# A change to a kernel

A Trainium2 kernel in Tile for eight cores. Each change is traced through the code before it is run; then its result is given, and at the end why.

## The inputs

From the reference program:

~~~python
D_MODEL = 2048
BATCH = 1
SEQ = 256
DEPTH = 1
GRID_W = 64
MEM_LEN = 256
EPS = 1e-6
NA_HEADS = 8
NA_HEAD_DIM = 128
NA_WIDTH = NA_HEADS * NA_HEAD_DIM
NA_ROWS_MAX = 8
NA_COLS = 16
MLA_HEADS = 8
MLA_Q_RANK = 512
MLA_KV_RANK = 256
MLA_NOPE_DIM = 128
MLA_ROPE_DIM = 64
MLA_V_DIM = 128
MLA_QK_DIM = MLA_NOPE_DIM + MLA_ROPE_DIM
MLA_WIDTH = MLA_HEADS * MLA_V_DIM
ROPE_THETA = 10000.0
Q_BLOCK = 128
D_MIX = NA_WIDTH + MLA_WIDTH
IN_WIDTH = 3 * NA_WIDTH + MLA_Q_RANK + MLA_KV_RANK + MLA_ROPE_DIM
X_HEADS = 4
X_HEAD_DIM = D_MODEL // X_HEADS
D_FF = ((8 * D_MODEL + 3 * 256 - 1) // (3 * 256)) * 256
kernel_name = "hybrid_natten_mla_encoder"
_drawn_inputs = setup_float32
def setup_float32(seed: int = 0) -> dict:
    key = jax.random.key(0)
    ks = jax.random.split(key, 24)
    def dense(k, shape, fan_in):
        return jax.random.normal(k, shape, jnp.float32) * (fan_in ** -0.5)
    def gain(k, shape):
        return 1.0 + 0.02 * jax.random.normal(k, shape, jnp.float32)
    L = DEPTH
    return {
        "x": jax.random.normal(ks[0], (BATCH, SEQ, D_MODEL), jnp.float32),
        "mem": jax.random.normal(ks[1], (BATCH, MEM_LEN, D_MODEL), jnp.float32),
        "ln_mix": gain(ks[2], (L, D_MODEL)),
        "w_in": dense(ks[3], (L, D_MODEL, IN_WIDTH), D_MODEL),
        "q_norm": gain(ks[4], (L, MLA_Q_RANK)),
        "kv_norm": gain(ks[5], (L, MLA_KV_RANK)),
        "w_uq": dense(ks[6], (L, MLA_Q_RANK, MLA_HEADS * MLA_QK_DIM), MLA_Q_RANK),
        "w_ukv": dense(ks[7], (L, MLA_KV_RANK, MLA_HEADS * (MLA_NOPE_DIM + MLA_V_DIM)), MLA_KV_RANK),
        "na_rpb": 0.1 * jax.random.normal(ks[8], (L, NA_HEADS, 2 * NA_ROWS_MAX - 1, 2 * NA_COLS - 1), jnp.float32),
        "na_out_norm": gain(ks[9], (L, NA_WIDTH)),
        "mla_out_norm": gain(ks[10], (L, MLA_WIDTH)),
        "w_out": dense(ks[11], (L, D_MIX, D_MODEL), D_MIX),
        "ln_mem": gain(ks[12], (L, D_MODEL)),
        "mem_norm": gain(ks[13], (L, D_MODEL)),
        "w_xq": dense(ks[14], (L, D_MODEL, D_MODEL), D_MODEL),
        "w_xk": dense(ks[15], (L, D_MODEL, D_MODEL), D_MODEL),
        "w_xv": dense(ks[16], (L, D_MODEL, D_MODEL), D_MODEL),
        "w_xo": dense(ks[17], (L, D_MODEL, D_MODEL), D_MODEL),
        "ln_ffn": gain(ks[18], (L, D_MODEL)),
        "w_gate": dense(ks[19], (L, D_MODEL, D_FF), D_MODEL),
        "w_up": dense(ks[20], (L, D_MODEL, D_FF), D_MODEL),
        "w_down": dense(ks[21], (L, D_FF, D_MODEL), D_FF),
        "final_norm": gain(ks[22], (D_MODEL,)),
    }
def setup_float32(seed=0):
    import zlib
    import numpy as np
    out = dict(_drawn_inputs(seed))
    spreads = {}
    factors = {'q_norm': 5.442,
     'kv_norm': 3.457,
     'na_out_norm': 5.333,
     'mla_out_norm': 5.487,
     'ln_mem': 8.0,
     'mem_norm': 8.0,
     'ln_ffn': 5.115,
     'final_norm': 2.828}
    for name, (base, spread) in spreads.items():
        noise = np.random.default_rng([zlib.crc32(name.encode()), seed]).standard_normal(out[name].shape)
        drawn = base * np.exp(spread * noise) if base else spread * noise
        out[name] = __import__('jax').numpy.asarray(drawn.astype(out[name].dtype))
    for name, factor in factors.items():
        out[name] = (out[name] * factor).astype(out[name].dtype)
    return out
def setup_inputs():
    return {k: jnp.asarray(v).astype(jnp.bfloat16) for k, v in setup_float32(0).items()}
~~~

## The kernel

This version passes the check below. Parts that the changes do not touch are left out, as marked.

~~~python
import numpy as np
from concourse import mybir, bass
from concourse.libnrt import PhysicalAddress, get_dma_mask_from_physical, logical_to_physical_core_id
F16 = mybir.dt.float16
F32 = mybir.dt.float32
BF = mybir.dt.bfloat16
AF = mybir.ActivationFunctionType
OP = mybir.AluOpType
AX = mybir.AxisListType
ALL = ("core_a", "core_b", "hbm")
EPS = 1e-6
def input_shard_spec():
    col = (None, None, ALL)
    return {
        "w_uq": col, "w_ukv": col, "w_out": col,
        "w_xq": col, "w_xk": col, "w_xv": col, "w_xo": col,
        "w_gate": col, "w_up": col, "w_down": (None, ALL, None),
        "na_rpb": (None, ALL, None, None),
        "na_out_norm": (None, ALL), "mla_out_norm": (None, ALL),
        "ln_mem": (None, ALL), "ln_ffn": (None, ALL),
    }
def _tables():
# ... lines 23 to 26 left out
    rope = np.concatenate([np.tile(cos, (4, 1)), np.tile(np.concatenate([sin, -sin], 0), (2, 1))], 1)
# ... lines 28 to 35 left out
    J = np.zeros((128, 128), np.float16)
# ... lines 37 to 49 left out
def _pack(d):
    off, o = {}, 0
    for k, v in d.items():
        off[k] = (o, v.shape[1])
        o += v.shape[1]
    return np.concatenate(list(d.values()), 1), off
def kernel(tc, ins, outs):
    nc = tc.nc
    V, A, T, S, Q = nc.vector, nc.scalar, nc.tensor, nc.sync, nc.gpsimd
# ... lines 59 to 64 left out
    G = [list(range(8))]
    W = {k: v[0] for k, v in ins.items() if k != "final_norm"}
    out = outs[0][0]
    SYNC = mybir.DependencyInfo(mybir.DependencyClass.Sync, mybir.DependencyReason.DATA)
    DEPTH = 4
    ET = mybir.EngineType
    ENG = {ET.PE, ET.Activation, ET.DVE, ET.Pool, ET.SP}
    with tc.sbuf_pool(name="perm", bufs=1) as PP, tc.psum_pool(name="ps", bufs=8) as PSP:
        def psum():
            return PSP.tile([128, 512], F32, name="psb", tag="psb")
        cur = [PP]
        def sb(shape, dt, name, tag=None):
            return cur[0].tile(shape, dt, name=name, tag=tag or name)
        c_all = sb([128, 8, 2, 256], F16, "c_all")
# ... lines 79 to 83 left out
        s_all = [sb([128, 256], F32, f"s_all{q}") for q in range(2)]
# ... lines 85 to 91 left out
        NS = 40
        with tc.collective(replica_groups=G, shared_outs=[t[:] for t in shared], sems=NS) as cc, tc.manual_schedule(engines=ENG):
            sems = list(cc.sems)
            def xch(dst, src, kind, pat):
                sem = sems.pop(0)
                inc = cc.remote_dma_broadcast_einops(dst, src, remote_sem=sem, **{kind: pat})
                cc.wait_inc(sem, inc, acquire=[dst])
            def xch_pair(dst, src):
                sem = sems.pop(0)
                inc = None
                for arm in tc.SwitchCoreId([ET.Pool], n=512):
                    first = arm.logical - arm.logical % 8
                    to = logical_to_physical_core_id(first + (arm.logical % 8 ^ 1), arm.node_id_4, trn_type="TRN2")
                    mask = get_dma_mask_from_physical(arm.pa.phys, to)
                    pa = PhysicalAddress.from_phys(to)
                    n = bin(mask).count("1")
                    assert inc in (None, n)
                    inc = n
                    cc.remote_dma(dst, src, remote_sem=sem, pid=pa.pnc, routing_id=pa.rid, dma_engine_mask=mask)
                cc.wait_inc(sem, inc, acquire=[dst])
            stream, depth = [], [DEPTH]
            def wload(dst, src):
                d = S.dma_start(out=dst, in_=src)
                if len(stream) >= depth[0]:
                    tc.add_manual_dep(d.ins, stream[-depth[0]].ins.name, SYNC, reason="bounded DMA queue")
                stream.append(d)
            def rows(ap):
                return ap.rearrange("(k p) c -> p k c", p=128)
            def wload_k(tile, src, step):
                v = rows(src)
                n = v.shape[1]
                for k in range(0, n, step):
                    wload(tile[:, k:k + step, :], v[:, k:k + step, :])
# ... lines 125 to 128 left out
            sel32 = sb([128, 128], F32, "sel32")
            def D(n):
                o, w = o16[n]
                return k16[:, o:o + w]
            w_out = sb([128, 16, 256], BF, "w_out")
# ... lines 134 to 141 left out
            kxT = sb([128, 2, 256], F16, "kxT")
            def rsqrt(dst, src, scale=1.0):
                n = dst.shape[0]
                A.activation(dst, src, AF.Ln, bias=epst[0:n, :], scale=scale)
                A.activation(dst, dst, AF.Exp, scale=-0.5)
            def rstd_bcast(parts, sel, name):
                ps = psum()
                n = 0
                for ssd in parts:
                    w = ssd.shape[1]
                    T.matmul(ps[:, n:n + w], k8[:, sel, :], ssd, start=True, stop=True)
                    n += w
                r = sb([128, n], F32, name)
                rsqrt(r[:], ps[:, 0:n])
                return r
            def softmax_a(srcs, names, scales):
                hs = []
                for ps, name, scale in zip(srcs, names, scales):
                    nm = sb([128, 1], F32, name + "nm")
                    V.reduce_max(nm[:], ps[:, 0:256], axis=AX.X, negate=True)
                    if scale is not None:
                        V.tensor_tensor(nm[:], nm[:], scale, op=OP.mult)
                    hs.append((sb([128, 256], F16, name + "p"), sb([128, 1], F32, name + "rs"), sb([128, 128], F16, name + "dg"), nm, name))
                for (p, rs, dg, nm, name), ps, scale in zip(hs, srcs, scales):
                    A.activation(p[:], ps[:, 0:256], AF.Exp, bias=nm[:], scale=1.0 if scale is None else scale, accum_out=rs[:])
                    V.reciprocal(rs[:], rs[:])
                    V.tensor_scalar(dg[:], id16[:], rs[:], None, op0=OP.mult)
                return [(p, dg, name) for p, rs, dg, nm, name in hs]
            def softmax_b(h):
                p, dg, name = h
                pt = psum()
                pT = sb([128, 2, 128], F16, name + "pT")
                for kt in range(2):
                    T.matmul(pt[:, kt * 128:(kt + 1) * 128], p[:, kt * 128:(kt + 1) * 128], dg[:], start=True, stop=True)
                V.tensor_copy(pT[:].rearrange("p a b -> p (a b)"), pt[:, 0:256])
                return pT
            def ssq_a(src, name):
                t = sb(list(src.shape), BF, "sq" + name)
                A.activation(t[:], src, AF.Square)
                return t
            def ssq_b(t, name, dst):
                shp = list(t.shape)
                ps = psum()
                w = shp[-1]
                if len(shp) == 3:
                    for c in range(shp[1]):
                        T.matmul(ps[0:1, 0:w], onesb[:], t[:, c, :], start=(c == 0), stop=(c == shp[1] - 1))
                else:
                    T.matmul(ps[0:1, 0:w], onesb[:], t[:], start=True, stop=True)
                r = sb([1, w], F32, "ssr" + name)
                cp = V.tensor_copy(r[:], ps[0:1, 0:w])
                xch(dst[:], r[:], "repeat", "R p t -> S (R p) t")
                return cp
            with tc.sbuf_pool(name="early", bufs=1) as EP, tc.sbuf_pool(name="early2", bufs=1) as EQ:
                cur[0] = EP
                w_c = EP.tile([128, 16, 128], BF, name="w_c")
                w_qkv = EP.tile([128, 3, 16, 128], BF, name="w_qkv")
                w_uq = EP.tile([128, 4, 192], BF, name="w_uq")
                w_ukv = EP.tile([128, 2, 256], BF, name="w_ukv")
                rope_t = EP.tile([128, 2, 256], F32, name="rope_t")
                brev = EP.tile([128, 2, 256], BF, name="brev")
                x_sb = EP.tile([128, 2, 2048], BF, name="x_sb", tag="xin")
                jk = u1_all[0][:].rearrange("p a b c -> p (a b c)").bitcast(BF)[:, 0:1024]
                grow = EP.tile([16, 128], BF, name="grow")
                grow2 = EP.tile([32, 128], BF, name="grow2")
                jk2 = u1_all[1][:].rearrange("p a b c -> p (a b c)").bitcast(BF)[:, 0:1024]
                w_xv = EQ.tile([128, 16, 256], BF, name="w_xv")
                warm = [w_xv[:].rearrange("p a b -> p (a b)")]
                ones32 = EP.tile([128, 128], F32, name="ones32")
                A.dma_start(out=id16[:], in_=t_id[:, :])
                for q in range(2):
                    for h in range(2):
                        wload(x_sb[:, q, h * 1024:(h + 1) * 1024], W["x"][q * 128:(q + 1) * 128, h * 1024:(h + 1) * 1024])
                        if q + h == 0:
                            S.dma_start(out=grow[:], in_=W["ln_mix"].rearrange("(k p) -> k p", p=128))
# ... lines 217 to 222 left out
                def warm_pe(n):
                    ps = psum()
                    for _ in range(n):
                        T.matmul(ps[:], warm[0][:, 0:128], warm[0][:, 0:512], start=True, stop=True)
                warm_pe(6)
                r0 = 0
                for n in ("mem_norm", "q_norm", "kv_norm", None, "na_out_norm", "mla_out_norm", "ln_mem", "ln_ffn"):
                    if n is None:
                        r0 += 2
                        continue
                    v = W[n].rearrange("(k p) -> k p", p=128)
                    Q.dma_start(out=grow2[r0:r0 + v.shape[0], :], in_=v)
                    r0 += v.shape[0]
                spid = S.partition_id()
                coff = 3072 + (spid - spid // 7) * 128 - (spid // 6) * 64
                coff = nc.s_assert_within(coff, 3072, 3776, skip_runtime_bounds_check_because="pid is in range(8)")
                wload_k(w_c, W["w_in"][:, bass.ds(coff, 128)], 4)
                S.dma_start(out=k8[:].rearrange("p a b -> p (a b)"), in_=t_s8[:, :])
                wload_k(w_qkv[:, 0], W["w_in"][:, bass.ds(spid * 128, 128)], 4)
                wload(w_uq[:], rows(W["w_uq"]))
                wload(w_ukv[:], rows(W["w_ukv"]))
                wload(rope_t[:].rearrange("p a b -> p (a b)"), t_rope[:, :])
                wk = rows(W["w_in"][:, bass.ds(spid * 128 + 1024, 128)])
                for k in (0, 4):
                    wload(w_qkv[:, 1, k:k + 4, :], wk[:, k:k + 4, :])
                def gains(src, n, dst):
                    ps = psum()
                    T.matmul(ps[:, 0:n], src[:], id16[0:n, 0:n], start=True, stop=True)
                    V.tensor_copy(dst, ps[:, 0:n])
                def transp(src, q, kg, goff, dst, na):
                    ps = psum()
                    for k in range(4):
                        T.matmul(ps[:, k * 128:(k + 1) * 128], src[:, q, (kg * 4 + k) * 128:(kg * 4 + k + 1) * 128], id16[:], start=True, stop=True)
                    nv = 4 - na
                    if nv:
                        V.tensor_tensor(dst[:, kg * 4:kg * 4 + nv, q * 128:(q + 1) * 128], ps[:, 0:nv * 128].rearrange("p (a b) -> p a b", a=nv),
                                        g32[:, goff + kg * 4:goff + kg * 4 + nv].unsqueeze(2).broadcast_to([128, nv, 128]), op=OP.mult)
                    for k in range(nv, 4):
                        kk = kg * 4 + k
                        A.activation(dst[:, kk, q * 128:(q + 1) * 128], ps[:, k * 128:(k + 1) * 128], AF.Copy, scale=g32[:, goff + kk:goff + kk + 1])
                o_flat = c_all[:].rearrange("p a b c -> p (a b c)").bitcast(BF)
                class Stats:
                    def __init__(self, src, name):
                        self.src, self.name = src, name
                        self.s4 = sb([128, 2, 2], F32, "s4" + name)
                        self.s2 = sb([128, 2], F32, "s2" + name)
                    def half(self, q, h, dve=False):
                        a, b = (jk, jk2) if self.name == "x" else (o_flat[:, 0:1024], o_flat[:, 2048:3072])
                        v = self.src[:, q, h * 1024:(h + 1) * 1024]
                        if dve:
                            V.scalar_tensor_tensor(b, v, 1.0, v, op0=OP.mult, op1=OP.mult, accum_out=self.s4[:, q, h:h + 1])
                        else:
                            A.activation(a, v, AF.Square, accum_out=self.s4[:, q, h:h + 1])
                    def sums(self):
                        V.tensor_tensor(self.s2[:], self.s4[:, :, 0], self.s4[:, :, 1], op=OP.add)
                        self.ds = EP.tile([128, 2, 128], F32, name="ds" + self.name, tag="ds")
                        for q in range(2):
                            V.tensor_scalar(self.ds[:, q, :], id32[:], self.s2[:, q:q + 1], None, op0=OP.mult)
                    def finish(self):
                        ps = psum()
                        T.matmul(ps[:, 0:256], ones32[:], self.ds[:].rearrange("p a b -> p (a b)"), start=True, stop=True)
                        self.row = EP.tile([128, 256], F32, name="Rr" + self.name)
                        rsqrt(self.row[:], ps[:, 0:256], 1.0 / 2048)
                        rsqrt(self.s2[:], self.s2[:], 1.0 / 2048)
                gains(grow, 16, g32[:, 0:16])
                xT = EQ.tile([128, 16, 256], F16, name="xT", tag="xT")
                stx = Stats(x_sb, "x")
                for q in range(2):
                    for kg in range(4):
                        transp(x_sb, q, kg, 0, xT, 4 if q == 1 and kg == 3 else 0)
                        if kg % 2 == 0:
                            stx.half(q, kg // 2)
                    if q == 0:
                        V.tensor_copy(id32[:], id16[:])
                gains(grow2, 32, g32[:, 16:48])
                stx.sums()
                gc = sb([128, 1], F32, "gc")
                vpid = V.partition_id()
                V.tensor_copy(gc[:], g32[:, bass.ds(vpid + 32, 1)])
                gna, gmla = g32[:, 40:41], g32[:, 41:42]
                warm_pe(5)
                psc = psum()
                for k in range(16):
                    T.matmul(psc[:, 0:256], w_c[:, k, :], xT[:, k, :], start=(k == 0), stop=(k == 15))
                    if k == 11:
                        stx.finish()
                c32 = sb([128, 256], F32, "c32")
                V.tensor_tensor(c32[:], psc[:, 0:256], stx.row[:], op=OP.mult)
                c_snd = sb([128, 2, 256], F16, "c_snd")
                A.activation(c_snd[:, 0, :], c32[:], AF.Copy, scale=gc[:])
                V.scalar_tensor_tensor(c_snd[:, 1, :], c32[:], gc[:], c_snd[:, 0, :], op0=OP.mult, op1=OP.subtract)
                sqc = ssq_a(c32[:], "c")
                xch(c_all[:], c_snd[:], "repeat", "R p h t -> S p R h t")
                qT = sb([128, 256], F16, "qT")
                kT = sb([128, 256], F16, "kT")
                vn = sb([128, 2, 128], F16, "vn")
                ps = psum()
                for k in range(8):
                    T.matmul(ps[:, 0:256], w_qkv[:, 0, k, :], xT[:, k, :], start=(k == 0), stop=False)
                ssr = ssq_b(sqc, "c", ssc)
                for k in range(8, 16):
                    T.matmul(ps[:, 0:256], w_qkv[:, 0, k, :], xT[:, k, :], start=False, stop=(k == 15))
                warm_pe(9)
                V.scalar_tensor_tensor(qT[:], ps[:, 0:256], 128 ** -0.5, stx.row[:], op0=OP.mult, op1=OP.mult)
                for k in (8, 12):
                    wload(w_qkv[:, 1, k:k + 4, :], wk[:, k:k + 4, :])
                    if k == 8:
                        tc.add_manual_dep(stream[-1].ins, ssr.ins.name, SYNC, reason="send first")
                S.dma_start(out=k16[:], in_=t16[:, :])
                for r in range(4):
                    S.dma_start(
                        out=brev[(r % 2) * 64:(r % 2) * 64 + 64, r // 2, :].rearrange("p (a b) -> p a b", a=4),
                        in_=bass.AP(ins["na_rpb"], 31 * (7 - r) - 48, [[1, 64], [31, 4], [1, 64]]))
                wload_k(w_qkv[:, 2], W["w_in"][:, bass.ds(spid * 128 + 2048, 128)], 4)
                mem_sb = EP.tile([128, 2, 2048], BF, name="mem_sb", tag="xin")
                for q in range(2):
                    for h in range(2):
                        wload(mem_sb[:, q, h * 1024:(h + 1) * 1024], W["mem"][q * 128:(q + 1) * 128, h * 1024:(h + 1) * 1024])
                xo = EP.tile([128, 2, 256], BF, name="xo")
                w_xk = EQ.tile([128, 16, 256], BF, name="w_xk")
                wload_k(w_xk, W["w_xk"], 4)
                wload_k(w_out, W["w_out"], 4)
                wload(xo[:], rows(W["x"][:, bass.ds(spid * 256, 256)]))
                wload_k(w_xv, W["w_xv"], 4)
                wload_k(w_xq, W["w_xq"], 4)
                wload_k(w_xo, W["w_xo"], 4)
                depth[0] = 3
                for h, n in ((0, "w_gate"), (1, "w_up")):
                    wload_k(wga[:, h], W[n][:, 0:256], 4)
                def attn_out(q, m, pT, vt, g):
                    ps = psum()
                    for kt in range(2):
                        T.matmul(ps[:, 0:128], vt[:, kt, :], pT[:, kt, :], start=(kt == 0), stop=(kt == 1))
                    y = sb([128, 128], F16, f"y{q}{m}")
                    V.tensor_scalar(y[:], ps[:, 0:128], g, None, op0=OP.mult)
                    xch(y_all[q][m][:], y[:], "repeat", "R p t -> S p R t")
                    return ssq_a(ps[:, 0:128], f"y{q}{m}")
                cos, sin = rope_t[:, 0, :], rope_t[:, 1, :]
                def rope(E, src, name):
                    t = sb([128, 256], F32, name + "t")
                    u = sb([128, 256], F32, name + "u")
                    E.tensor_tensor(t[64:128, :], src[64:128, 0:256], cos[64:128, :], op=OP.mult)
                    E.tensor_tensor(u[64:96, :], src[96:128, 0:256], sin[96:128, :], op=OP.mult)
                    E.tensor_tensor(u[96:128, :], src[64:96, 0:256], sin[64:96, :], op=OP.mult)
                    E.tensor_tensor(t[64:128, :], t[64:128, :], u[64:128, :], op=OP.add)
                    return t
                kr32 = sb([128, 256], F32, "kr32")
                Q.tensor_tensor(kr32[64:128, :], c_all[64:128, 6, 0, :], c_all[64:128, 6, 1, :], op=OP.add)
                krot = rope(Q, kr32, "kr")
                kr = sb([128, 2, 256], F16, "kr")
                Q.tensor_copy(kr[64:128, 0, :], krot[64:128, :])
                Q.tensor_tensor(kr[64:128, 1, :], krot[64:128, :], kr[64:128, 0, :], op=OP.subtract)
                def proj_T(w, k0, nk, c0, cn, p0=0):
                    ps = psum()
                    n = 0
                    for k in range(nk):
                        for h in range(2):
                            T.matmul(ps[p0:p0 + cn, 0:256], w[:, k, c0:c0 + cn], c_all[:, k0 + k, h, :], start=(n == 0), stop=(n == 2 * nk - 1))
                            n += 1
                    return ps
                psr = proj_T(w_uq, 0, 4, 128, 64, 64)
                Rkv = rstd_bcast([ssc[:]], 1, "Rkv")
                psq = proj_T(w_uq, 0, 4, 0, 128)
                psk = proj_T(w_ukv, 4, 2, 0, 128)
                ps = psum()
                for kt in range(2):
                    T.matmul(ps[:, 2 * kt:2 * kt + 2], ssc[:, kt * 128:(kt + 1) * 128], k8[:, 0:2, 0], start=True, stop=True)
                RC = sb([128, 2, 2], F32, "RC")
                kn = sb([128, 2, 256], F16, "kn")
# ... lines 392 to 394 left out
                qrot = rope(V, psr, "qr")
                A.activation(qr[64:128, 0, :], qrot[64:128, :], AF.Copy)
                A.activation(qn[:, 0, :], psq[:, 0:256], AF.Copy)
                V.tensor_tensor(kn32[:], psk[:, 0:256], Rkv[:], op=OP.mult)
                V.tensor_tensor(qr[64:128, 1, :], qrot[64:128, :], qr[64:128, 0, :], op=OP.subtract)
                A.activation(kn[:, 0, :], kn32[:], AF.Copy)
                V.tensor_tensor(qn[:, 1, :], psq[:, 0:256], qn[:, 0, :], op=OP.subtract)
                V.tensor_tensor(kn[:, 1, :], kn32[:], kn[:, 0, :], op=OP.subtract)
                rsqrt(RC[:].rearrange("p a b -> p (a b)"), ps[:, 0:4])
                V.tensor_scalar(RC[:, :, 0], RC[:, :, 0], 192 ** -0.5, None, op0=OP.mult)
                ps = psum()
                vm = sb([128, 2, 128], F16, "vm")
                for kt in range(2):
                    n = 0
                    for k in range(2):
                        for h in range(2):
                            T.matmul(ps[:, kt * 128:(kt + 1) * 128], c_all[:, 4 + k, h, kt * 128:(kt + 1) * 128], w_ukv[:, k, 128:256], start=(n == 0), stop=(n == 3))
                            n += 1
                for kt in range(2):
                    A.activation(vm[:, kt, :], ps[:, kt * 128:(kt + 1) * 128], AF.Copy, scale=RC[:, kt, 1:2])
                msk = sb([128, 2, 256], BF, "msk")
                for q in range(2):
                    Q.tensor_tensor(msk[:, q, :], brev[:, q, :], D("mask"), op=OP.add)
                psm = []
                for q in range(2):
# ... lines 420 to 424 left out
                    for n, (l, r) in enumerate(mm):
                        T.matmul(ps[:, 0:256], l, r, start=(n == 0), stop=(n == len(mm) - 1))
                    psm.append(ps)
                memT = EQ.tile([128, 16, 256], F16, name="memT")
                stm = Stats(mem_sb, "m")
                def mem_T(n):
                    transp(mem_sb, n // 4, n % 4, 16, memT, 2)
                hml = softmax_a(psm, ["ml0", "ml1"], [RC[:, 0, 0:1], RC[:, 1, 0:1]])
                ps = psum()
                for k in range(16):
                    T.matmul(ps[:, 0:256], w_qkv[:, 1, k, :], xT[:, k, :], start=(k == 0), stop=(k == 15))
                V.tensor_tensor(kT[:], ps[:, 0:256], stx.row[:], op=OP.mult)
                pTm = [softmax_b(hml[q]) for q in range(2)]
                sqml = [attn_out(q, 1, pTm[q], vm, gmla) for q in range(2)]
                psn = []
                for q in range(2):
                    ps = psum()
                    T.matmul(ps[:, 0:256], qT[:, q * 128:(q + 1) * 128], kT[:], start=True, stop=False)
                    T.matmul(ps[:, 0:256], D("J"), msk[:, q, :], start=False, stop=True)
                    psn.append(ps)
                for q in range(2):
                    ssq_b(sqml[q], f"y{q}1", ssy[q][1])
                hna = softmax_a(psn, ["na0", "na1"], [None, None])
                for n in range(2):
                    mem_T(n)
                stm.half(0, 0)
                ps = psum()
                for q in range(2):
                    for k in range(16):
                        T.matmul(ps[:, q * 128:(q + 1) * 128], xT[:, k, q * 128:(q + 1) * 128], w_qkv[:, 2, k, :], start=(k == 0), stop=(k == 15))
                for q in range(2):
                    A.activation(vn[:, q, :], ps[:, q * 128:(q + 1) * 128], AF.Copy, scale=stx.s2[:, q:q + 1])
                pT = [softmax_b(hna[q]) for q in range(2)]
                sqna = [attn_out(q, 0, pT[q], vn, gna) for q in range(2)]
                for n in range(2, 5):
                    mem_T(n)
                for q in range(2):
                    ssq_b(sqna[q], f"y{q}0", ssy[q][0])
                for n in range(5, 8):
                    mem_T(n)
                stm.half(1, 0)
                stm.half(0, 1, True)
                stm.half(1, 1, True)
                stm.sums()
                V.tensor_copy(sel32[:], D("selsum"))
                pst = psum()
                for ct in range(2):
                    for q in range(2):
                        T.matmul(pst[:, ct * 256 + q * 128:ct * 256 + (q + 1) * 128], xo[:, q, ct * 128:(ct + 1) * 128], id16[:], start=True, stop=True)
                V.tensor_copy(xTo[:].rearrange("p a b -> p (a b)"), pst[:])
                cur[0] = PP
                def bc(r):
                    return r.unsqueeze(1).broadcast_to([128, 2, 128])
                def v2(ap):
                    return ap.rearrange("p (a b) -> p a b", a=2)
                x1 = [sb([128, 2, 128], F32, f"x1{q}") for q in range(2)]
                x2 = [sb([128, 2, 128], F32, f"x2{q}") for q in range(2)]
                def send_norm(xt, goff, dst, q, nm):
                    u = sb([128, 2, 128], F16, f"u{nm}{q}")
                    V.tensor_tensor(u[:], xt[:], g32[:, goff:goff + 2].unsqueeze(2).broadcast_to([128, 2, 128]), op=OP.mult)
                    xch(dst[:], u[:], "repeat", "R p c t -> S p R c t")
                    return ssq_a(xt[:], f"{nm}{q}")
                def out_mm(q, m):
                    ps = psum()
                    for ct in range(2):
                        for r in range(8):
                            T.matmul(ps[:, ct * 128:(ct + 1) * 128], w_out[:, m * 8 + r, ct * 128:(ct + 1) * 128],
                                     y_all[q][m][:, r, :], start=(r == 0), stop=(r == 7))
                    return ps
                def xk_mm(dt):
                    ps = psum()
                    for k in range(16):
                        T.matmul(ps[:, 0:256], w_xk[:, k, dt * 128:(dt + 1) * 128], memT[:, k, :], start=(k == 0), stop=(k == 15))
                    return ps
                vx = PP.tile([128, 2, 256], F16, name="vx")
                def xv(kt):
                    ps = psum()
                    for k in range(16):
                        T.matmul(ps[:, 0:256], memT[:, k, kt * 128:(kt + 1) * 128], w_xv[:, k, :], start=(k == 0), stop=(k == 15))
                    A.activation(vx[:, kt, :], ps[:, 0:256], AF.Copy, scale=stm.s2[:, kt:kt + 1])
                def kx_mm(dt):
                    ps = xk_mm(dt)
                    if dt == 0:
                        stm.finish()
                    V.scalar_tensor_tensor(kxT[:, dt, :], ps[:, 0:256], 512 ** -0.5, stm.row[:], op0=OP.mult, op1=OP.mult)
                def kx_mm(dt):
                    ps = xk_mm(dt)
                    if dt == 0:
                        stm.finish()
                    V.scalar_tensor_tensor(kxT[:, dt, :], ps[:, 0:256], 512 ** -0.5, stm.row[:], op0=OP.mult, op1=OP.mult)
                t1 = []
                for q in range(2):
                    ps = out_mm(q, 1)
                    Ry = rstd_bcast([ssy[q][1][:]], 2, f"Rm{q}")
                    t = sb([128, 2, 128], F32, f"t1{q}")
                    V.tensor_tensor(t[:], v2(ps[:, 0:256]), bc(Ry[:]), op=OP.mult)
                    V.tensor_tensor(t[:], t[:], xTo[:, :, q * 128:(q + 1) * 128], op=OP.add)
                    t1.append(t)
                hn = []
                for q in range(2):
                    Ry = rstd_bcast([ssy[q][0][:]], 2, f"Rn{q}")
                    hn.append((out_mm(q, 0), Ry))
                sqa = []
                for q in range(2):
                    ps, Ry = hn[q]
                    t2 = sb([128, 2, 128], F32, f"t2{q}", tag="t2")
                    V.tensor_tensor(t2[:], v2(ps[:, 0:256]), bc(Ry[:]), op=OP.mult)
                    V.tensor_tensor(x1[q][:], t1[q][:], t2[:], op=OP.add)
                    sqa.append(send_norm(x1[q], 42, u1_all[q], q, "a"))
                kx_mm(0)
                for q in range(2):
                    ssq_b(sqa[q], f"a{q}", ss1[q])
                kx_mm(1)
                xv(0)
                def xq(q):
                    R1 = rstd_bcast([ss1[q][:]], 3, f"R1{q}")
                    ps = psum()
                    for dt in range(2):
                        for k in range(16):
                            T.matmul(ps[:, dt * 128:(dt + 1) * 128], w_xq[:, k, dt * 128:(dt + 1) * 128], u1_all[q][:, k // 2, k % 2, :], start=(k == 0), stop=(k == 15))
                    qx = sb([128, 2, 128], F16, f"qx{q}")
                    V.tensor_tensor(qx[:], v2(ps[:, 0:256]), bc(R1[:]), op=OP.mult)
                    ps = psum()
                    for dt in range(2):
                        T.matmul(ps[:, 0:256], qx[:, dt, :], kxT[:, dt, :], start=(dt == 0), stop=(dt == 1))
                    sx = sb([128, 256], F32, f"sx{q}")
                    A.activation(sx[:], ps[:, 0:256], AF.Copy)
                    xch_pair(s_all[q][:], sx[:])
                    return sx
                sxs = [xq(q) for q in range(2)]
                xv(1)
            with tc.sbuf_pool(name="late", bufs=1, reuse_waits="tile") as LP:
                wgb = LP.tile([128, 2, 16, 448], BF, name="wgb")
                w_d = LP.tile([128, 5, 2048], BF, name="w_d")
                w_d5 = LP.tile([128, 2, 512], BF, name="w_d5")
                for k in range(0, 16, 2):
                    for h, n in ((0, "w_gate"), (1, "w_up")):
                        wload(wgb[:, h, k:k + 2, :], rows(W[n][:, 256:704])[:, k:k + 2, :])
                wload(gfin[:], bass.AP(ins["final_norm"], 0, [[256, 8], [0, 16], [1, 256]]))
                for f in range(5):
                    for h in range(2):
                        wload(w_d[:, f, h * 1024:(h + 1) * 1024], W["w_down"][f * 128:(f + 1) * 128, h * 1024:(h + 1) * 1024])
                wd5 = W["w_down"][640:704, :].rearrange("p (a b c) -> p b a c", a=2, b=2)
                for h in range(2):
                    wload(w_d5[64 * h:64 * h + 64, :, :], wd5[:, h])
                for q in range(2):
                    V.tensor_tensor(s_all[q][:], sxs[q][:], s_all[q][:], op=OP.add)
                    (h,) = softmax_a([s_all[q]], [f"xa{q}"], [None])
                    pT = softmax_b(h)
                    ps = psum()
                    for c in range(2):
                        for kt in range(2):
                            T.matmul(ps[:, c * 128:(c + 1) * 128], vx[:, kt, c * 128:(c + 1) * 128], pT[:, kt, :], start=(kt == 0), stop=(kt == 1))
                    o_s = sb([128, 2, 128], F16, f"o_s{q}")
                    V.tensor_copy(o_s[:], v2(ps[:, 0:256]))
                    xch(o_all[q], o_s[:], "repeat", "R p c t -> S p R c t")
                warm[0] = w_out[:].rearrange("p a b -> p (a b)")
                warm_pe(6)
                sqb = []
                for q in range(2):
                    ps = psum()
                    for ct in range(2):
                        for d in range(16):
                            T.matmul(ps[:, ct * 128:(ct + 1) * 128], w_xo[:, d, ct * 128:(ct + 1) * 128], o_all[q][:, d // 2, d % 2, :], start=(d == 0), stop=(d == 15))
                    V.tensor_tensor(x2[q][:], v2(ps[:, 0:256]), x1[q][:], op=OP.add)
                    sq = send_norm(x2[q], 44, u2_all[q], q, "b")
# ... lines 591 to 594 left out
                def gate_up(q):
                    R2 = []
                    def act(gp, up, np, nt, dsts):
# ... lines 598 to 601 left out
                        rb = R2[0][0:np, :].unsqueeze(1).broadcast_to([np, nt, 128])
                        rbu = rb if up[1] == 0 else R2[0][up[1]:up[1] + np, :].unsqueeze(1).broadcast_to([np, nt, 128])
                        V.tensor_tensor(g_, gp, rb, op=OP.mult)
                        A.activation(e_, g_, AF.Exp, scale=-1.0)
                        V.tensor_tensor(u_, up[0], rbu, op=OP.mult)
                        Q.tensor_tensor(u_, g_, u_, op=OP.mult)
                        A.activation(e_, e_, AF.Copy, bias=1.0)
                        V.reciprocal(e_, e_)
                        for d in dsts:
                            V.tensor_tensor(d, u_, e_, op=OP.mult)
                    def mm(ps, col, w, m0, mw, p0=0):
                        for k in range(16):
                            T.matmul(ps[p0:p0 + mw, col * 128:(col + 1) * 128], w[:, k, m0:m0 + mw], u2_all[q][:, k // 2, k % 2, :], start=(k == 0), stop=(k == 15))
                    def v3(ap):
                        return ap.rearrange("p (a b) -> p a b", b=128)
                    for gi in range(2):
                        ps = psum()
                        w, o = (wga, 0) if gi == 0 else (wgb, 0)
                        for h in range(2):
                            for m in range(2):
                                mm(ps, h * 2 + m, w[:, h], o + m * 128, 128)
                        if gi == 0:
                            R2.append(rstd_bcast([ss2[q][:]], 3, f"R2{q}"))
                        act(v3(ps[:, 0:256]), (v3(ps[:, 256:512]), 0), 128, 2, [aT[q][:, gi * 2:gi * 2 + 2, :]])
                    ps = psum()
# ... lines 627 to 633 left out
                    act(v3(ps[0:64, 0:128]), (v3(ps[64:128, 0:128]), 64), 64, 1, [aT[q][0:64, 5:6, :], aT[q][64:128, 5:6, :]])
                def down(q, half, mid=None):
                    pp = [psum(), psum()]
                    last = q == 1 and half == 1
                    h0 = half * 1024
                    for i in range(2):
                        n = half * 2 + i
                        for f in range(5):
                            T.matmul(pp[i][:], aT[q][:, f, :], w_d[:, f, n * 512:(n + 1) * 512], start=(f == 0), stop=False)
                        if last:
                            T.matmul(pp[i][:], aT[q][64 * i:64 * i + 64, 5, :], w_d5[64 * i:64 * i + 64, half, :], start=False, stop=True)
                            if i == 0:
                                A.activation(part[q][:, h0:h0 + 512], pp[0][:], AF.Copy)
                                if mid is not None:
                                    mid()
                    if last:
                        V.tensor_copy(part[q][:, h0 + 512:h0 + 768], pp[1][:, 0:256])
                        A.activation(part[q][:, h0 + 768:h0 + 1024], pp[1][:, 256:512], AF.Copy)
                    else:
                        for i in range(2):
# ... lines 654 to 670 left out
                def final_b(q, h):
                    x3, ss3 = h
                    ps = psum()
                    T.matmul(ps[:, 0:1], sel32[:], ss3[:], start=True, stop=True)
                    rsqrt(ss3[:], ps[:, 0:1])
                    fo = sb([128, 256], BF, f"fo{q}")
                    V.scalar_tensor_tensor(fo[:], x3[:], ss3[:], gfin[:], op0=OP.mult, op1=OP.mult)
                    xch(f_all[q], fo[:], "repeat", "R p n -> S p R n")
                    ov = out[q * 128:(q + 1) * 128, :].rearrange("(r p) (j n) -> j p r n", r=8, j=8)
                    for j in range(8):
                        (A if q == 1 and j % 2 else S).dma_start(out=ov[j], in_=f_all[q][16 * j:16 * j + 16, :, :])
# ... lines 682 to 698 left out
~~~

## The check

Each version is built for the chip and then run in the instruction-level simulator with its race detector on. The run must end, and the outputs must be finite and agree with the reference within bounds. A version can fail by a data race, a semaphore race, a deadlock, NaN or inf, wrong values, a read of memory that it has not written, or a refusal by the build. The simulator fills memory that was never written with NaN and refuses most reads of bytes that still belong to an earlier tile. Tile gives a tile its slot at its first write; tiles of one tag take their slots in the order in which the code first writes them, while other ready work may be reordered; a deadlock over slots is found when the kernel is built. The race detector takes semaphore waits and drains, with what follows from them, as order. Queue order serves between TensorE's matmuls and transposes, except in the row-tile case below; on another engine it does not order a compute instruction's write after an earlier compute instruction's read, whatever the distance. It also counts as data races, when nothing orders them, two engines on one PSUM bank and 32-partition quadrant, reads included; two matmuls from different row tiles of one tiling mode into one bank and quadrant; and two Pool instructions in which different Q7 cores both read or both write the same 16 partitions, the cores being counted from each operand's start partition. A wait on an engine's compute instruction covers its earlier compute instructions. Most reads of SBUF or PSUM bytes last written under another tensor's name are refused, padding included.

## Change 1, to the kernel above

~~~diff
--- before.py
+++ after.py
@@ -340,9 +340,9 @@
                         wload(mem_sb[:, q, h * 1024:(h + 1) * 1024], W["mem"][q * 128:(q + 1) * 128, h * 1024:(h + 1) * 1024])
                 xo = EP.tile([128, 2, 256], BF, name="xo")
                 w_xk = EQ.tile([128, 16, 256], BF, name="w_xk")
+                wload(xo[:], rows(W["x"][:, bass.ds(spid * 256, 256)]))
+                wload_k(w_out, W["w_out"], 4)
                 wload_k(w_xk, W["w_xk"], 4)
-                wload_k(w_out, W["w_out"], 4)
-                wload(xo[:], rows(W["x"][:, bass.ds(spid * 256, 256)]))
                 wload_k(w_xv, W["w_xv"], 4)
                 wload_k(w_xq, W["w_xq"], 4)
                 wload_k(w_xo, W["w_xo"], 4)
@@ -433,8 +433,15 @@
                 ps = psum()
                 for k in range(16):
                     T.matmul(ps[:, 0:256], w_qkv[:, 1, k, :], xT[:, k, :], start=(k == 0), stop=(k == 15))
-                V.tensor_tensor(kT[:], ps[:, 0:256], stx.row[:], op=OP.mult)
+                psk2 = ps
+                psv = psum()
+                def v_proj(q):
+                    for k in range(16):
+                        T.matmul(psv[:, q * 128:(q + 1) * 128], xT[:, k, q * 128:(q + 1) * 128], w_qkv[:, 2, k, :], start=(k == 0), stop=(k == 15))
                 pTm = [softmax_b(hml[q]) for q in range(2)]
+                V.tensor_tensor(kT[:], psk2[:, 0:256], stx.row[:], op=OP.mult)
+                v_proj(0)
+                A.activation(vn[:, 0, :], psv[:, 0:128], AF.Copy, scale=stx.s2[:, 0:1])
                 sqml = [attn_out(q, 1, pTm[q], vm, gmla) for q in range(2)]
                 psn = []
                 for q in range(2):
@@ -442,36 +449,24 @@
                     T.matmul(ps[:, 0:256], qT[:, q * 128:(q + 1) * 128], kT[:], start=True, stop=False)
                     T.matmul(ps[:, 0:256], D("J"), msk[:, q, :], start=False, stop=True)
                     psn.append(ps)
+                v_proj(1)
+                hna = softmax_a(psn, ["na0", "na1"], [None, None])
+                A.activation(vn[:, 1, :], psv[:, 128:256], AF.Copy, scale=stx.s2[:, 1:2])
                 for q in range(2):
                     ssq_b(sqml[q], f"y{q}1", ssy[q][1])
-                hna = softmax_a(psn, ["na0", "na1"], [None, None])
-                for n in range(2):
+                pT = [softmax_b(hna[q]) for q in range(2)]
+                for n in range(1):
                     mem_T(n)
-                stm.half(0, 0)
-                ps = psum()
-                for q in range(2):
-                    for k in range(16):
-                        T.matmul(ps[:, q * 128:(q + 1) * 128], xT[:, k, q * 128:(q + 1) * 128], w_qkv[:, 2, k, :], start=(k == 0), stop=(k == 15))
-                for q in range(2):
-                    A.activation(vn[:, q, :], ps[:, q * 128:(q + 1) * 128], AF.Copy, scale=stx.s2[:, q:q + 1])
-                pT = [softmax_b(hna[q]) for q in range(2)]
                 sqna = [attn_out(q, 0, pT[q], vn, gna) for q in range(2)]
-                for n in range(2, 5):
-                    mem_T(n)
                 for q in range(2):
                     ssq_b(sqna[q], f"y{q}0", ssy[q][0])
-                for n in range(5, 8):
-                    mem_T(n)
-                stm.half(1, 0)
-                stm.half(0, 1, True)
-                stm.half(1, 1, True)
-                stm.sums()
-                V.tensor_copy(sel32[:], D("selsum"))
                 pst = psum()
                 for ct in range(2):
                     for q in range(2):
                         T.matmul(pst[:, ct * 256 + q * 128:ct * 256 + (q + 1) * 128], xo[:, q, ct * 128:(ct + 1) * 128], id16[:], start=True, stop=True)
                 V.tensor_copy(xTo[:].rearrange("p a b -> p (a b)"), pst[:])
+                for n in range(1, 4):
+                    mem_T(n)
                 cur[0] = PP
                 def bc(r):
                     return r.unsqueeze(1).broadcast_to([128, 2, 128])
@@ -497,20 +492,14 @@
                         T.matmul(ps[:, 0:256], w_xk[:, k, dt * 128:(dt + 1) * 128], memT[:, k, :], start=(k == 0), stop=(k == 15))
                     return ps
                 vx = PP.tile([128, 2, 256], F16, name="vx")
-                def xv(kt):
+                def xv_mm(kt):
                     ps = psum()
                     for k in range(16):
                         T.matmul(ps[:, 0:256], memT[:, k, kt * 128:(kt + 1) * 128], w_xv[:, k, :], start=(k == 0), stop=(k == 15))
+                    return ps
+                def xv_evac(kt, ps):
                     A.activation(vx[:, kt, :], ps[:, 0:256], AF.Copy, scale=stm.s2[:, kt:kt + 1])
-                def kx_mm(dt):
-                    ps = xk_mm(dt)
-                    if dt == 0:
-                        stm.finish()
-                    V.scalar_tensor_tensor(kxT[:, dt, :], ps[:, 0:256], 512 ** -0.5, stm.row[:], op0=OP.mult, op1=OP.mult)
-                def kx_mm(dt):
-                    ps = xk_mm(dt)
-                    if dt == 0:
-                        stm.finish()
+                def kx_evac(dt, ps):
                     V.scalar_tensor_tensor(kxT[:, dt, :], ps[:, 0:256], 512 ** -0.5, stm.row[:], op0=OP.mult, op1=OP.mult)
                 t1 = []
                 for q in range(2):
@@ -520,6 +509,8 @@
                     V.tensor_tensor(t[:], v2(ps[:, 0:256]), bc(Ry[:]), op=OP.mult)
                     V.tensor_tensor(t[:], t[:], xTo[:, :, q * 128:(q + 1) * 128], op=OP.add)
                     t1.append(t)
+                for n in range(4, 6):
+                    mem_T(n)
                 hn = []
                 for q in range(2):
                     Ry = rstd_bcast([ssy[q][0][:]], 2, f"Rn{q}")
@@ -531,11 +522,22 @@
                     V.tensor_tensor(t2[:], v2(ps[:, 0:256]), bc(Ry[:]), op=OP.mult)
                     V.tensor_tensor(x1[q][:], t1[q][:], t2[:], op=OP.add)
                     sqa.append(send_norm(x1[q], 42, u1_all[q], q, "a"))
-                kx_mm(0)
+                for n in range(6, 8):
+                    mem_T(n)
                 for q in range(2):
                     ssq_b(sqa[q], f"a{q}", ss1[q])
-                kx_mm(1)
-                xv(0)
+                psx = [xk_mm(0)]
+                stm.half(0, 0)
+                stm.half(0, 1, True)
+                stm.half(1, 0)
+                stm.half(1, 1, True)
+                stm.sums()
+                V.tensor_copy(sel32[:], D("selsum"))
+                psx.append(xk_mm(1))
+                stm.finish()
+                for dt in range(2):
+                    kx_evac(dt, psx[dt])
+                xv_evac(0, xv_mm(0))
                 def xq(q):
                     R1 = rstd_bcast([ss1[q][:]], 3, f"R1{q}")
                     ps = psum()
@@ -552,7 +554,7 @@
                     xch_pair(s_all[q][:], sx[:])
                     return sx
                 sxs = [xq(q) for q in range(2)]
-                xv(1)
+                psx = xv_mm(1)
             with tc.sbuf_pool(name="late", bufs=1, reuse_waits="tile") as LP:
                 wgb = LP.tile([128, 2, 16, 448], BF, name="wgb")
                 w_d = LP.tile([128, 5, 2048], BF, name="w_d")
@@ -567,17 +569,28 @@
                 wd5 = W["w_down"][640:704, :].rearrange("p (a b c) -> p b a c", a=2, b=2)
                 for h in range(2):
                     wload(w_d5[64 * h:64 * h + 64, :, :], wd5[:, h])
-                for q in range(2):
+                def sx_add(q):
                     V.tensor_tensor(s_all[q][:], sxs[q][:], s_all[q][:], op=OP.add)
-                    (h,) = softmax_a([s_all[q]], [f"xa{q}"], [None])
+                def xout(q, h):
                     pT = softmax_b(h)
                     ps = psum()
                     for c in range(2):
                         for kt in range(2):
                             T.matmul(ps[:, c * 128:(c + 1) * 128], vx[:, kt, c * 128:(c + 1) * 128], pT[:, kt, :], start=(kt == 0), stop=(kt == 1))
+                    return ps
+                def osend(q, ps):
                     o_s = sb([128, 2, 128], F16, f"o_s{q}")
                     V.tensor_copy(o_s[:], v2(ps[:, 0:256]))
                     xch(o_all[q], o_s[:], "repeat", "R p c t -> S p R c t")
+                sx_add(0)
+                (ha,) = softmax_a([s_all[0]], ["xa0"], [None])
+                xv_evac(1, psx)
+                sx_add(1)
+                (hb,) = softmax_a([s_all[1]], ["xa1"], [None])
+                pa = xout(0, ha)
+                osend(0, pa)
+                pb = xout(1, hb)
+                osend(1, pb)
                 warm[0] = w_out[:].rearrange("p a b -> p (a b)")
                 warm_pe(6)
                 sqb = []
~~~

### Trace

1. The hunks in order.
 - Load order: `xo`, `w_out`, `w_xk` replaces `w_xk`, `w_out`, `xo`. Same tiles, same `wload` chain on the SP queue.
 - kT and v: `psk2` keeps the k bank. `psv` is one PSUM tile (tag `psb`) written by `v_proj(0)` and `v_proj(1)`. The kT evacuation moves behind `softmax_b`.
 - NA part: `vn[:, q]` evacuations split; `hna`, `pT`, `mem_T(0)` reordered; the four `stm.half` calls, `stm.sums()` and `sel32` leave; `pst`/`xTo` come earlier; `mem_T(1..3)` follow.
 - Helpers: `xv` becomes `xv_mm`/`xv_evac`; both copies of `kx_mm` become `kx_evac`.
 - `mem_T(4..5)` after `t1`; `mem_T(6..7)` after both `send_norm(..., "a")`.
 - After `ssq_b(sqa[q], ...)`: `xk_mm(0)`, the four halves, `sums`, `sel32`, `xk_mm(1)`, `finish`, the evacuations.
 - `psx = xv_mm(1)` stays inside the early pools; `xv_evac(1, psx)` moves into the late pool.
 - Late softmax: split into `sx_add`, `xout`, `osend`.

2. Loads. Does any SP load now wait for something behind it? `xo` (EP), `w_out` (perm) and `w_xk` (EQ) are separate tags with fresh slots. Each of these `wload`s waits for the one `depth[0]` back. First readers `pst`, `out_mm` and `xk_mm` all trace after the loads. Closed by `if len(stream) >= depth[0]`.

3. `psv`. `v_proj(0)` runs k = 0, 7, 15 into columns 0:128 with start at k=0 and stop at k=15. ScalarE then reads `psv[:, 0:128]`. `v_proj(1)` writes columns 128:256 of the same bank. Could TensorE and ScalarE collide, or could the second start spoil the first? Both accesses are to one tensor in one bank, which Tile serialises. The start clears bits, not data, and group 0 is complete. ScalarE's `vn[:, 0]` waits only for `v_proj(0)` and `stx.s2`, written by `stx.finish()` much earlier, so no cycle appears.

4. PSUM slots. As an upper bound there: `psm` two, `psk2`, `psv`, `pt` two: six of `bufs=8`. Then `attn_out` needs one at a time; `psm` was freed by the two exps before `softmax_b`. Later `hn` two, plus `Ry` banks that free on their Ln, plus one transp bank. In the tail `psx` is held over at most one `pt` and one `ps` bank: three. No tile waits for a reader queued behind its own writer.

5. `kT`. `V.tensor_tensor(kT[:], psk2...)` precedes the `psn` matmuls in the text and reads `stx.row`. VectorE reaches it after the two `softmax_b` copies, whose matmuls follow the k projection on TensorE without needing kT. Order holds.

6. mem path. n=0, 1..3, 4..5, 6..7 covers q = n//4 in {0,1} and kg = n%4 in 0..3, each once. `xk_mm(0)` traces after `mem_T(7)`. `stm.s4` gets all four entries before `stm.sums()`, then `stm.finish()` writes `stm.row` and rescales `stm.s2` before `kx_evac` and `xv_evac(0)`. Values are complete. `sel32` is still set before `final_b`.

7. The junk output of the halves. For name "m", `half` writes `o_flat[:, 0:1024]` on ScalarE and `o_flat[:, 2048:3072]` on VectorE, with `o_flat = c_all[:]...bitcast(BF)`. Who else writes `c_all` late? `osend` does `xch(o_all[q], o_s[:], ...)`. The definition of `o_all` falls in lines left out. The printed evidence for aliasing is the name `o_flat` for a flat view of `c_all`, `o_all[q]` passed without `[:]`, and sizes: `c_all` is 8*2*256 F16 and two `o_all[q]` of 8*2*128 F16 fill it exactly. Any such split meets at least one of the junk ranges.

8. What ordered those writes before the change? VectorE's `stm.sums()` waited for ScalarE's halves and stood on VectorE's queue before `V.tensor_tensor(u[:], xt[:], ...)` in `send_norm`. `sums` and that `u` are separate VectorE instructions, but the two ScalarE halves are waited for by completion, and a wait on a VectorE instruction covers its earlier ones. So a core's `u1` broadcast carried the fact that its junk writes were finished. Every peer needs all eight `u1` parts for `xq`, so every peer's `osend` came later.

9. After the change, take core C = 0 and peer X = 4, whose pair partner is 5. C's last broadcasts before `o_all` are `xch(dst[:], u[:])` to `u1_all` and `ssq_b(sqa[q], ...)` to `ss1[q]`. The four halves stand after them on ScalarE and VectorE. Does C send X anything later that X needs before its `osend(0)`? `xq` waits for `u1_all[q]` and `ss1[q]`, then `xch_pair` goes to `arm.logical % 8 ^ 1`. X waits for core 5 only; core 5 waits for `u1`, `ss1` and its own halves. C's `sx`, which does follow C's halves through `kxT`, goes to core 1 alone. So X can reach `osend(0)` with no event from C after `ss1[1]`.

10. Could something else make X wait? X's `cc.wait_inc` calls are per received tensor, and none between `ss1` and `o_all` comes from C. C's own wait on the `o_all` semaphore protects C's reads of `o_all`, not the arrival of the remote write against C's earlier junk writes. One `tc.collective` opens at the top, so a readiness signal at its start would precede the halves. The printed lines show no later signal per transfer. C's `stm.half(0, 0)`, `(1, 0)` on ScalarE and `(0, 1)`, `(1, 1)` on VectorE are therefore unordered with six peers' writes. If a junk write came late it would also spoil the attention output, but the missing order is there on every schedule.

11. `xv_evac(1, psx)`. `scale=stm.s2[:, 1:2]` is read after the `with` of `EP` has closed; `stm` was made with `cur[0] = EP`, before `cur[0] = PP`. Do late tiles overwrite those bytes? `wgb`, `w_d` and `w_d5` take 28672 + 20480 + 2048 = 51200 bytes. The printed EP tiles before `stm.s2` sum to roughly 52 KB, so overlap depends on the layout, and the printed lines do not tell how a read after a pool's close is treated. This is a second hazard, less firmly decided than step 9.

12. Late softmax. `sx_add(1)` on VectorE waits for the partner's second `sx`, sent in the partner's `xq(1)`, which depends on nothing in this block. `vx[:, 1]` is written before `xout(0, ha)`. `osend(0)` precedes `osend(1)` on all cores, so semaphores are popped in the same order as before.

13. Weighing. Arithmetic, banks and slots close. Moving `stm.half` behind the `u1` and `ss1` sends takes away the only order between a core's junk writes into `c_all` and unpaired peers' remote writes of `o_all`. That fault is present on every schedule, given the alias in step 7. The read of `stm.s2` after its pool closed is second and might be met at the build. The forecast is a data race on the `c_all` bytes.

Verdict before the run: it fails with a data race (chance of passing: 17 in 100).

### Result

The version failed with a data race.

~~~text
concourse.bass_interp.WorkerRaceCondition: Worker process crashed during simulation: 1 (exit code 1), 2 (exit code 1), 3 (exit code 1), 4 (exit code 1), 5 (exit code 1), 6 (exit code 1), 7 (exit code 1)
Worker 1 raised bass_rust.RaceCondition: Multi-core race on c_all_100: prior op issued by core 0, current op issued by core 2 (detected on core 0)
WRITE(c_all_100) without proper synchronization with prior op WRITE(c_all_100) which is core 0 Activation instruction #62, but this WRITE is only synchronized with core 0 Activation instructions through #56.
Prior Instruction I-883 : ACT Activation wait:S[Activation_88]>=60 out=[dt.bfloat16@c_all_100_set:[[4096, 128], [1, 1024]], dt.float32@s4m_488_set+2:[[4, 128], [1, 1]]] in=[dt.bfloat16@mem_sb_359_set+2048:[[4096, 128], [1, 1024]], 0, 1, 0] func=ActivationFunctionType.Square  update:S[Activation_88]++1 layer=timed_kernel
Current Instruction I-2137 :  PL RemoteDMABroadcastHostgenTriggerAnt wait:S[DVE_88]>=100 out=[dt.float16@c_all_100_set:[[4096, 128], [1, 2048]]] in=[dt.float16@o_s0_2135_set:[[256, 128], [1, 256]]] contiguous_bytes=512 remote_sem=117 remote_sem_name=collective_16_88 local_sem_update=SyncUpdate(sync_type='semaphore', id=161, ant_name='DMAHOSTGEN1_88', update_mode='sem-add-imm', update_value=16, update_reg=None) src_stride_d=0 src_stride_i=262144 src_stride_j=0 dst_stride_s=512 dst_stride_i=262144 dst_stride_j=0 dim_i=128 dim_j=1 dst_shared=False cce=0 cce_dtype=0 replica_group_size=8 port_peer_ [cut]
Prior Instruction Traceback:
File "kernel.py", line 532, in kernel
stm.half(1, 0)
File "kernel.py", line 275, in half
A.activation(a, v, AF.Square, accum_out=self.s4[:, q, h:h + 1])
Current Instruction Traceback:
File "kernel.py", line 591, in kernel
~~~

## Trying a fix

Steps 7 to 9 found it: core 0's ACT #62, `stm.half(1, 0)`, against core 2's `o_s0` broadcast into `c_all_100`, ordered only through #56. The junk needs local bytes: `w_c`, dead after `psc`, holds both ranges. Step 11's `stm.s2`, read after its pool closes, moves to `PP`.

~~~diff
--- before.py
+++ after.py
@@ -266,7 +266,7 @@
                         self.src, self.name = src, name
                         self.s4 = sb([128, 2, 2], F32, "s4" + name)
-                        self.s2 = sb([128, 2], F32, "s2" + name)
+                        self.s2 = PP.tile([128, 2], F32, name="st2" + name, tag="st2" + name)
                     def half(self, q, h, dve=False):
-                        a, b = (jk, jk2) if self.name == "x" else (o_flat[:, 0:1024], o_flat[:, 2048:3072])
+                        a, b = (jk, jk2) if self.name == "x" else [w_c[:, i:i + 8, :].rearrange("p a b -> p (a b)") for i in (0, 8)]
                         v = self.src[:, q, h * 1024:(h + 1) * 1024]
                         if dve:
~~~

No peer writes `w_c`; each engine gets 8 * 128 = 1024 BF16 elements of it, disjoint, and Tile orders them after the `psc` matmuls. Late loads that reuse the bytes wait for the halves, which need nothing from those loads. The two `s2` tiles only change pools, a few bytes that stay allocated later. The remaining risk is another race on buffers in left-out lines, reached only after `o_s0`; it weighs little. Chance of passing: 83 in 100.

The patched version passed the check.

The run confirms that the patched version passes the check; it was not run on a chip. The patch cures the race, because the junk writes no longer touch bytes that a peer pushes into, and it keeps the late halves. It gives up the earlier release of `w_c`: late loads that reuse its bytes wait for the halves. Calling it dead after `psc` rests on the printed lines. The `s2` hunk was not tested alone, so its need is unproven.

## Why change 1 failed

A remote write needs synchronization with an earlier write of the same bytes; that rule comes from the message. Before the change `stm.sums()` waited for ScalarE's halves and stood on VectorE's queue ahead of the `u` product, so each `u1` broadcast vouched for them. Change 1 puts the halves behind the `u1` and `ss1` sends, and core 0's later `sx` goes to core 1 alone, so nothing that core 2 waits for before its `o_s0` broadcast follows core 0's halves.

On a chip a core would have to lag its peers by their whole `xq`, pair exchange and softmax before the junk could spoil received data, and no printed line shows that.

The trace in hindsight. The forecast was right, and steps 7 to 10 decided it. Step 7 inferred the `c_all` alias, whose definition is left out, from names and sizes; the message confirms it: 2048 elements from offset 0 are one `o_all[q]`, half of 4096. Step 10's remark on a start signal was a guess and was not needed.

Step 11's 51200 bytes recount (28672 + 20480 + 2048); its "roughly 52 KB" holds only if tiles declared in left-out lines are added, since the printed declarations give about 49 KB. Its second hazard, `stm.s2` read after the pool closes, was not what the run reported. The patched version moves the tile to `PP`, so its pass does not show whether that read would have failed.

To carry over. When scratch writes share bytes with a buffer that peers push into, and they are moved behind a send, check that every peer's push still waits for some event that follows those writes, directly or through another core; a pairwise exchange orders only the partner and what in turn waits for the partner.
